# A change to a kernel

A Trainium2 kernel in Tile. Each change is traced through the code before it is run; then its result is given, and at the end why.

## The inputs

From the reference program:

~~~python
D_MODEL = 1024
BATCH = 1
SEQ = 256
DEPTH = 2
GRID_W = 64
CTX_LEN = 256
ROPE_THETA = 10000.0
NORM_EPS = 1e-6
SUBLN_EPS = 1e-5
LN_EPS = 1e-5
Q_BLOCK = 128
A_GROUPS = 8
A_WIDTH = D_MODEL // 2
A_GROUP_DIM = A_WIDTH // A_GROUPS
A_CHUNK = 128
B_HEADS = 4
B_HEAD_DIM = 64
B_V_DIM = 2 * B_HEAD_DIM
B_WIDTH = B_HEADS * B_V_DIM
B_QK = B_HEADS * 2 * B_HEAD_DIM
EVEN_IN = 3 * A_WIDTH + 2 * B_QK + 2 * B_WIDTH
EVEN_MIX = A_WIDTH + B_WIDTH
EVEN_SPLITS = (A_WIDTH, 2 * A_WIDTH, 3 * A_WIDTH, 3 * A_WIDTH + B_QK,
               3 * A_WIDTH + 2 * B_QK, 3 * A_WIDTH + 2 * B_QK + B_WIDTH)
C_HEADS = 8
C_NOPE = 128
C_ROPE = 64
C_V = 128
C_Q_RANK = 256
C_KV_RANK = 128
C_WIDTH = C_HEADS * C_V
ODD_IN = C_Q_RANK + C_KV_RANK + C_ROPE + C_WIDTH
ODD_SPLITS = (C_Q_RANK, C_Q_RANK + C_KV_RANK, C_Q_RANK + C_KV_RANK + C_ROPE)
N_EVEN = (DEPTH + 1) // 2
N_ODD = DEPTH // 2
F32 = jnp.float32
GLA_HEADS = 4
GLA_VW = D_MODEL // 2
GLA_DV = GLA_VW // GLA_HEADS
GLA_LORA = 16
def setup_inputs(seed=0):
    out = dict(first_inputs(seed))
    for name, value in second_inputs(seed + 1).items():
        if name != "x":
            out[name + "_2"] = value
    return out
def setup_inputs(seed=0):
    import zlib
    import numpy as np
    out = dict(_drawn_inputs(seed))
    spreads = {}
    factors = {'norm_w': 4.775,
     'ada_b': 3.534,
     'a_bs': 7.172,
     'a_ln_w': 7.886,
     'a_ln_b': 8.0,
     'b_lq1': 4.838,
     'b_lk1': 2.781,
     'b_lq2': 200.0,
     'b_lk2': 4.395,
     'b_subln_w': 6.906,
     'c_q_norm_w': 8.0,
     'c_kv_norm_w': 8.0,
     'gla_a_b_2': 4.827,
     'gla_norm_g_2': 4.761,
     'rwkv_w2_2': 8.0,
     'rwkv_a0_2': 3.099,
     'rwkv_k_k_2': 3.323,
     'rwkv_lnx_g_2': 2.803,
     'rwkv_lnx_b_2': 4.949}
    for name, (base, spread) in spreads.items():
        noise = np.random.default_rng([zlib.crc32(name.encode()), seed]).standard_normal(out[name].shape)
        drawn = base * np.exp(spread * noise) if base else spread * noise
        out[name] = __import__('jax').numpy.asarray(drawn.astype(out[name].dtype))
    for name, factor in factors.items():
        out[name] = (out[name] * factor).astype(out[name].dtype)
    return out
~~~

## The kernel

This version passes the check below. Parts that the changes do not touch are left out, as marked.

~~~python
import math
from contextlib import ExitStack, contextmanager
import numpy as np
import concourse.bass as bass
import concourse.bacc as bacc
import concourse.tile as tile
from concourse import mybir
from concourse.bass_utils import run_bass_kernel_spmd
F32 = mybir.dt.float32
F32R = mybir.dt.float32r
U32 = mybir.dt.uint32
F16 = mybir.dt.float16
AF = mybir.ActivationFunctionType
ALU = mybir.AluOpType
AX = mybir.AxisListType
PSUM = bass.MemoryType.PSUM
NOSYNC = mybir.DependencyInfo(mybir.DependencyClass.NoSync, mybir.DependencyReason.DATA)
P = 128
D = 1024
KB = 8
T = 256
def bc(ap, axis, n):
    shape = list(ap.shape)
    shape.insert(axis, n)
    return ap.unsqueeze(axis).to_broadcast(shape)
# ... lines 26 to 31 stand in the diff
MA = (0,)
MC = (0, 1, 3, 4, 6, 7)
MP = (1, 4, 7)
T0 = 1
HP = (1, 0, 1)
BS = 1
class After:
    def __init__(self, K, engine):
        self.K, self.engine = K, engine
    def __getattr__(self, op):
        def issue(*a, **k):
            r = getattr(self.engine, op)(*a, **k)
            self.K.tc.add_manual_dep(r.ins, self.K.lo_ins.name, NOSYNC, reason="weights before routing")
            return r
        return issue
class Halves:
    def __init__(self, *tiles):
        self.tiles = tiles
    def __getitem__(self, at):
        p, k, ts = at
        return self.tiles[k // 4][p, k % 4, ts]
class Ctx:
    def __init__(self, tc, i, o, st):
        self.tc, self.nc, self.i, self.o = tc, tc.nc, i, o
        pool = lambda name, bufs=1, **k: st.enter_context(tc.tile_pool(name=name, bufs=bufs, **k))
        self.cp = pool("cp")
        self.wp = pool("wp")
        self.ps = {}
        self.chain, self.last = False, None
        self.n_lo = 0
        self.held, self.holds = 0, {}
# ... lines 63 to 72 left out
        self.fc = self.cp.tile([P, KB], F32, name="fc")
        self.zero = self.cp.tile([P, KB], F32, name="zero")
# ... lines 75 to 77 left out
    def mm(self, *a, **k):
        ins = self.nc.tensor.matmul(*a, **k).ins
        if self.chain:
            if self.last is not None:
                self.tc.add_manual_dep(ins, self.last.name, NOSYNC, reason="order of the tensor engine")
            self.last = ins
# ... lines 84 to 87 left out
    def acc(self, name="acc"):
        return self.bank("acc", name)
    def aux(self, name="aux"):
        return self.bank("aux", name)
    @contextmanager
    def psum(self, **banks):
        with ExitStack() as st:
            old = dict(self.ps)
            for k, n in banks.items():
                self.ps[k] = st.enter_context(self.tc.tile_pool(name="ps_" + k, bufs=n, space=PSUM, reuse_waits="tile"))
            yield
            self.ps = old
# ... lines 100 to 103 left out
    def split(self, src, cols=1024):
        hi = self.wp.tile([P, 1024], F32R, tag="hi", name="hi", bufs=3)
        lo = self.wp.tile([P, 1024], F32R, tag="lo", name="lo", bufs=3)
        self.n_lo += 1
        e = self.nc.gpsimd if self.pool_lo and self.n_lo % self.pool_lo == 0 or self.held and HP[-self.held] else self.nc.vector
        self.split_to(hi[:, :cols], lo[:, :cols], src[:, :cols], e)
        return hi, lo
    def split_to(self, hi, lo, src, e=None):
        nc = self.nc
        nc.scalar.copy(hi, src)
        e = e or nc.vector
        self.lo_ins = e.tensor_sub(lo, src, hi.bitcast(F32)).ins
# ... lines 116 to 120 left out
    def unit(self, src, cols=1024):
        with self.tc.high_priority(AHEAD):
            return self.split(self.raw(src, cols), cols)
# ... lines 124 to 129 left out
    def to_fm(self, src, xh, xl, pool, mul, add):
        nc = self.nc
        for k in range(0, KB, 2):
# ... lines 133 to 146 left out
    def gemm_tm(self, xh, xl, tts, src, nchunk, evac, use="acc", us=(0, 1)):
        mm = self.nc.tensor.matmul
        for c in range(nchunk):
            acc = {}
            for u in us:
                hi, lo = self.unit(src[c, u])
                for tt in tts:
                    if u == us[0]:
                        acc[tt] = self.bank(use if isinstance(use, str) else use[tt], "acc")
                    a = acc[tt][:, :256]
                    ts = slice(tt * P, tt * P + P)
                    for k in range(4):
                        kk = u * 4 + k
                        ws = slice(k * 256, k * 256 + 256)
                        mm(a, xh[:, kk, ts], hi[:, ws], start=kk == us[0] * 4, stop=False)
                        mm(a, xh[:, kk, ts], lo[:, ws], start=False, stop=False)
                        mm(a, xl[:, kk, ts], hi[:, ws], start=False, stop=kk == us[-1] * 4 + 3)
                    if u == us[-1]:
                        evac(c, tt, a)
    def gemm_tm_steps(self, xh, xl, tts, src, evac):
        mm = self.nc.tensor.matmul
        units = [self.unit(src[u]) for u in range(2)]
        for tt in tts:
            a = self.acc()[:, :256]
            ts = slice(tt * P, tt * P + P)
            for kk in range(KB):
                hi, lo = units[kk // 4]
                ws = slice(kk % 4 * 256, kk % 4 * 256 + 256)
                mm(a, xh[:, kk, ts], hi[:, ws], start=kk == 0, stop=False)
                mm(a, xh[:, kk, ts], lo[:, ws], start=False, stop=False)
                mm(a, xl[:, kk, ts], hi[:, ws], start=False, stop=kk == 7)
                if kk % 2 and kk < 7:
                    yield
            evac(tt, a)
            yield
    def gemm_fm(self, xh, xl, cols, src, n, evac):
        for _ in self.gemm_fm_steps(xh, xl, cols, src, n, evac):
            pass
    def gemm_fm_steps(self, xh, xl, cols, src, n, evac):
        mm = self.nc.tensor.matmul
        w = cols.stop - cols.start
        for m in range(n):
            hi, lo = self.unit(src[m])
            a = self.acc()[:, :w]
            for k in range(KB):
                ws = slice(k * P, k * P + P)
                mm(a, hi[:, ws], xh[:, k, cols], start=k == 0, stop=False)
                mm(a, hi[:, ws], xl[:, k, cols], start=False, stop=False)
                mm(a, lo[:, ws], xh[:, k, cols], start=False, stop=k == KB - 1)
                if k < KB - 1:
                    yield
            evac(m, a)
# ... lines 199 to 244 left out
        cos, sin = half_tables(dim)
        c["rope_" + n] = np.stack([np.tile(cos.T, (P // (dim // 2), 1)),
                                   np.tile(np.concatenate([-sin.T, sin.T]), (P // dim, 1))], 1)
        c["perm_" + n] = swap_matrix(dim)
    c["later"] = b > a
    c["iota"] = np.tile(np.arange(P, dtype=np.float32), (P, 1))
    one2 = np.zeros((1, 32), np.float32)
    one2[0, :2] = 1.0
    c["one2"] = one2
    c = {k: np.ascontiguousarray(v, dtype=np.float32) for k, v in c.items()}
    for k in ("lev", "later"):
        c[k] = c[k].astype(np.uint32)
    return c
def tm_units(w):
    k, n = w.shape
    return w.reshape(2, 4, P, n // 256, 256).transpose(3, 0, 2, 1, 4).reshape(n // 256, 2, P, 1024)
def fm_units(w):
    k, n = w.shape
    return w.reshape(k // P, P, n // P, P).transpose(2, 1, 0, 3).reshape(n // P, P, k)
def cols_pf(v):
    return v.reshape(-1, P).T
def layout(I):
    L = {}
    L["x"] = I["x"].reshape(2, P, D)
    L["ctx"] = I["ctx"].reshape(2, P, D)
    ct = np.zeros((P, KB, 32), np.float32)
    ct[:, :, 0] = I["c"].reshape(KB, P).T
    ct[:, :, 1] = I["c_ctx"].reshape(KB, P).T
    L["ct"] = ct
    L["ada_w"] = np.stack([tm_units(I["ada_w"][l]) for l in range(2)])
    L["ada_b"] = I["ada_b"]
# ... lines 276 to 281 stand in the diff
    L["bs"] = I["a_bs"][0].T
    L["aln"] = np.stack([I["a_ln_w"][0], I["a_ln_b"][0]])
    L["lam"] = np.stack([I[k][0] for k in ("b_lq1", "b_lk1", "b_lq2", "b_lk2")])
    L["subln"] = I["b_subln_w"]
    L["ev_out"] = tm_units(I["even_w_out"][0])
    w = I["odd_w_in"][0]
    L["od_q"] = tm_units(w[:, :256])
    L["od_kv"] = fm_units(w[:, 256:384])
    L["od_kr"] = fm_units(np.concatenate([w[:, 384:448]] * 2, 1))
    L["od_z"] = fm_units(w[:, 448:])
    L["qnw"] = np.concatenate([cols_pf(I["c_q_norm_w"][0]), cols_pf(I["c_kv_norm_w"][0])], 1)
    w = I["c_wq_b"][0].reshape(2, P, 8, 192)
    w = np.concatenate([w[..., :P].reshape(2, P, 1024), w[..., P:].reshape(2, P, 512)], -1)
    L["wq"] = w.reshape(2, P, 3, 512).transpose(2, 1, 0, 3).reshape(3, P, 1024)
    w = I["c_wkv_b"][0].reshape(P, 8, 2, P)
    L["wkv"] = w.transpose(2, 0, 1, 3).reshape(2, P, 1024)
    L["od_out"] = tm_units(I["odd_w_out"][0])
    L["final_w"] = I["final_w"][None]
    L["final_wc"] = cols_pf(I["final_w"])
    w = I["even_w_in_2"][0]
    rw = 1552
    z = lambda n: np.zeros((D, n), np.float32)
    lora = np.concatenate([w[:, rw + 1536:rw + 1600], w[:, 1536:1552], z(48), w[:, rw + 1600:rw + 1696], z(32)], 1)
    L["e2_lora"] = fm_units(lora)
    L["e2_fm"] = np.concatenate([fm_units(w[:, rw + 512 * j:rw + 512 * j + 512]) for j in range(3)])
    L["e2_tm"] = tm_units(w[:, :1536])
    mu = I["rwkv_mu_2"][0]
    pad = lambda v, n: np.concatenate([v, np.zeros((n,) + v.shape[1:], np.float32)])
    L["mu"] = np.concatenate([cols_pf(mu[:1536]), pad(mu[1536:1600], 64)[:, None], pad(mu[1600:], 32)[:, None]], 1)
    rows = lambda v, at: pad(np.concatenate([np.zeros((at,) + v.shape[1:], np.float32), v]), P - at - v.shape[0])
    L["lw"] = np.concatenate([rows(I["rwkv_w2_2"][0], 0), rows(I["rwkv_a2_2"][0], 32), rows(I["rwkv_g2_2"][0], 0),
                              rows(I["gla_a_w2_2"][0], 64)], 1)
    L["w0"] = np.concatenate([I["rwkv_w0_2"], I["gla_a_b_2"]], 1)
    L["rcol"] = np.concatenate([cols_pf(v) for v in (I["rwkv_a0_2"][0], I["rwkv_k_k_2"][0], I["rwkv_k_a_2"][0],
                                                     I["rwkv_r_k_2"][0].reshape(-1), I["rwkv_lnx_g_2"][0],
# ... lines 317 to 328 left out
    L["peer_k"] = skz.reshape(2, P, 2048)
    L["peer_u"] = I["peer_u_2"].reshape(2, P, P, KB, P).transpose(0, 2, 4, 3, 1).reshape(2, P, P, D)
    L["peer_v"] = I["peer_v_2"].reshape(2, P, P, D).transpose(0, 2, 1, 3)
# ... lines 332 to 335 left out
def bcast_rows(ap, n=P):
    return ap.to_broadcast([n, ap.shape[-1]])
def body(tc, i, o, tap=None):
    with ExitStack() as st:
        K = Ctx(tc, i, o, st)
        nc = K.nc
        tap = tap or (lambda name, ap: None)
        xres = K.cp.tile([P, 2, D], F32, name="xres")
        first_block(K, xres, tap)
        second_block(K, xres, tap)
def ada(K, pool, sT, one2, layer, part, c):
    nc = K.nc
    a = K.bank("ext", "ada")
# ... lines 349 to 361 left out
def first_block(K, hl, tap):
    tc, nc, i = K.tc, K.nc, K.i
    mm = nc.tensor.matmul
    with ExitStack() as st:
        fp = st.enter_context(tc.tile_pool(name="fp", bufs=1))
        hc = fp.tile([P, 2, D], F32, name="hc")
        ht = [hl[:, 0, :], hl[:, 1, :], hc[:, 0, :], hc[:, 1, :]]
        sm = fp.tile([P, 64], F32, name="sm")
        sT = fp.tile([P, KB, 32], F32, name="sT")
        nc.sync.dma_start(sT, i["ct"])
        for t in range(2):
            nc.sync.dma_start(ht[t], i["x"][t])
            nc.sync.dma_start(ht[2 + t], i["ctx"][t])
# ... lines 375 to 380 left out
        nw = fp.tile([P, 2, KB], F32, name="nw")
# ... lines 382 to 387 left out
        s1 = fp.tile([P, 2, KB, 2], F32, name="s1")
        sh = fp.tile([P, 2, KB, 2], F32, name="sh")
        gate = fp.tile([P, 2, D], F32, name="gate")
        gate1 = fp.tile([P, D], F32, name="gate1")
        nc.scalar.activation(sT, sT, AF.Silu)
        def emit_ada(layer, part, c, R, after):
            def mm(*a, **k):
                ins = nc.tensor.matmul(*a, **k).ins
                if after is not None:
                    tc.add_manual_dep(ins, after.name, NOSYNC, reason="not to wait for the copy")
            if part < 2:
                ps = K.bank("ext", "adat")
# ... lines 400 to 408 left out
            else:
                ps = K.bank("ext", "adag")
# ... lines 411 to 413 left out
                if layer == 0:
                    nc.scalar.copy(gate[:, :, w], ps.rearrange("p (j d) -> p j d", j=2))
                else:
                    nc.scalar.copy(gate1[:, w], ps[:, :256])
        def ada_steps(pool, layer, parts):
            prev = None
            for c in range(4):
                for part in parts:
                    R, last = ada(K, pool, sT, one2, layer, part, c)
                    if prev:
                        emit_ada(*prev, last)
                    prev = layer, part, c, R
                    yield
            emit_ada(*prev, None)
        def rms_stats(src, n, rcol, eps, junk):
            nc.scalar.activation(junk, src, AF.Square, accum_out=sm[:, rcol:rcol + 1])
            nc.vector.tensor_scalar(sm[:, rcol:rcol + 1], sm[:, rcol:rcol + 1], 1.0 / n, eps, op0=ALU.mult, op1=ALU.add)
            K.rpow(sm[:, rcol:rcol + 1], sm[:, rcol:rcol + 1])
        def normalise(pool, done):
            xn = pool.tile([P, 4, D], F32, name="xn")
            for t in range(4):
                if done:
                    K.holds["p"] = rms_chunks(t)
                else:
                    rms_stats(ht[t], D, t, 1e-6, xn[:, t, :])
            for j in range(4):
                w = slice(j * 256, j * 256 + 256)
                for t in range(4):
                    if t % 2:
                        nc.scalar.mul(xn[:, t, w], ht[t][:, w], sm[:, t:t + 1])
                    else:
                        v = nc.vector.tensor_scalar(xn[:, t, w], ht[t][:, w], sm[:, t:t + 1], None, op0=ALU.mult).ins
                        if done and t >= TH:
                            K.behind(v, var[0])
                        K.holds["v"] = v
            K.held = HN if done else 0
            return xn
        def transposed(xn, k):
            ps = K.aux("xnT")
            for t in range(4):
                nc.tensor.transpose(ps[:, t * P:t * P + P], xn[:, t, k * P:k * P + P], K.ident)
            return ps
        def modulate(pool, layer, k, src, xh, xl):
            y = pool.tile([P, 512], F32, tag="mody", name="mody", bufs=2)
            for c in range(2):
                w = slice(c * T, c * T + T)
                g, b = s1[:, layer, k, c:c + 1], sh[:, layer, k, c:c + 1]
                if k % 3 == 2 or layer and k in MA:
                    nc.scalar.activation(y[:, w], src[:, w], AF.Identity, bias=b, scale=g)
                else:
                    v = nc.vector.tensor_scalar(y[:, w], src[:, w], g, b, op0=ALU.mult, op1=ALU.add).ins
                    if layer and k == HV:
                        K.holds["v"] = v
                    if not (layer and k in MC):
                        nc.scalar.activation(xh[:, k, w], src[:, w], AF.Identity, bias=b, scale=g)
            if k % 3 == 2 or layer and k in MC + MA:
                nc.scalar.copy(xh[:, k, :], y)
            e = nc.gpsimd if (k in MP if layer else k % 3 == 1) else nc.vector
            e.tensor_sub(xl[:, k, :], y, xh[:, k, :].bitcast(F32))
        var = [None]
        def rms_chunks(t):
            v = sm[:, t:t + 1]
            nc.vector.reduce_sum(v, sq4[:, t, :], axis=AX.X)
            var[0] = nc.vector.tensor_scalar(v, v, 1.0 / D, 1e-6, op0=ALU.mult, op1=ALU.add).ins
            return K.rpow(v, v).ins
        def square(t, c, pool):
            jk = pool.tile([P, 256], F32, tag="sqj", name="sqj", bufs=1)
            nc.scalar.activation(jk, ht[t][:, c * 256:c * 256 + 256], AF.Square, accum_out=sq4[:, t, c:c + 1])
        xp = st.enter_context(tc.tile_pool(name="xp", bufs=1))
        def xhl():
            return (xp.tile([P, KB, 512], F32R, tag="xh", name="xh"), xp.tile([P, KB, 512], F32R, tag="xl", name="xl"))
        def rope_fm(dst, src, sp):
            ps = K.aux("rot")
            mm(ps[:, :T], permax, src, start=True, stop=True)
            t1 = sp.tile([P, T], F32, tag="ropet", name="ropet", bufs=1)
            t2 = sp.tile([P, T], F32, tag="ropeu", name="ropeu", bufs=1)
            nc.gpsimd.tensor_mul(t1, src, rope[:, 0, :])
            nc.vector.tensor_mul(t2, ps[:, :T], rope[:, 1, :])
# ... lines 492 to 512 stand in the diff
            for k in range(KB):
                modulate(f2, 1, k, transposed(xn, k), xh, xl)
        with tc.tile_pool(name="f3", bufs=1, reuse_waits="tile") as f3:
            nc.sync.dma_start(K.fc, i["final_wc"])
            odd_layer(K, f3, xh, xl, xhl, ht, hc, rope_fm, gate1, square, tap)
        for t in range(2):
            K.holds["p"] = rms_chunks(t)
        for j in range(4):
            w = slice(j * 256, j * 256 + 256)
# ... lines 522 to 532 stand in the diff
    fa_ = ExitStack()
    fa = fa_.enter_context(tc.tile_pool(name="fa", bufs=1, reuse_waits="tile"))
    V = fa.tile([P, 4, 512], F32, name="V")
    ws = fa.tile([P, 8, P], F32, name="ws")
# ... lines 537 to 552 stand in the diff
        nc.vector.bn_stats(st6, V[:, t, :])
        nc.vector.bn_aggr(stat[:, t, 0:2], st6)
        nc.vector.tensor_scalar(stat[:, t, 1:2], stat[:, t, 1:2], 1e-5, None, op0=ALU.add)
        K.rpow(stat[:, t, 2:3], stat[:, t, 1:2])
        nc.vector.tensor_scalar(V[:, t, :], V[:, t, :], stat[:, t, 0:1], stat[:, t, 2:3], op0=ALU.subtract, op1=ALU.mult)
        nc.gpsimd.tensor_mul(V[:, t, :], V[:, t, :], aln[:, 0, :])
        nc.gpsimd.tensor_add(V[:, t, :], V[:, t, :], aln[:, 1, :])
    def mix_groups():
        for g in range(8):
            w = slice(g * 64, g * 64 + 64)
            ps = K.aux("mixed")[:, :256].rearrange("p (t d) -> p t d", t=4)
            mm(ps, ws[:, g, :], V[:, :, w], start=True, stop=True)
            nc.vector.scalar_tensor_tensor(U[:, :, w], ps, bs[:, g:g + 1], U[:, :, w], op0=ALU.add, op1=ALU.mult)
    def evac(c, t, a):
        seg, cc = divmod(c, 2)
        s = slice(cc * 256, cc * 256 + 256)
        if seg == 0:
            nc.scalar.activation(V[:, t, s], a, AF.Gelu)
            if cc == 1:
                gate_tile(t)
        elif seg == 1:
            nc.scalar.activation(U[:, t, s], a, AF.Gelu)
        elif seg == 2:
            z = f1.tile([P, 256], F32, tag="z", name="z", bufs=3)
            if c in FILL:
                nc.scalar.activation(z, a, AF.Tanh, scale=0.5)
                nc.vector.scalar_tensor_tensor(U[:, t, s], z, 1.0, U[:, t, s], op0=ALU.add, op1=ALU.mult)
                nc.vector.scalar_tensor_tensor(U[:, t, s], a, 0.5, U[:, t, s], op0=ALU.mult, op1=ALU.mult)
            else:
                nc.scalar.activation(z, a, AF.Silu)
                nc.vector.tensor_mul(U[:, t, s], U[:, t, s], z)
        elif seg == 3:
            nc.scalar.activation(ZB[:, t, s], a, AF.Silu)
            nc.vector.scalar_tensor_tensor(ZB[:, t, s].rearrange("p (h d) -> p h d", d=P),
                                           ZB[:, t, s].rearrange("p (h d) -> p h d", d=P), 0.8,
# ... lines 588 to 597 stand in the diff
            ada_step()
    nc.scalar.activation(lm[:, 0:2], lm[:, 0:2], AF.Exp)
    nc.vector.tensor_sub(lm[:, 2:3], lm[:, 0:1], lm[:, 1:2])
    nc.vector.tensor_scalar(lm[:, 2:3], lm[:, 2:3], 0.2, -1.0, op0=ALU.add, op1=ALU.mult)
    fa_.close()
    fb = tc.tile_pool(name="fb", bufs=1, reuse_waits="tile")
    fb_ = ExitStack()
    fb = fb_.enter_context(fb)
    heads = fb.tile([P, 2, 4, 512], F32R, name="heads")
    Q = [fb.tile([P, 2, 512], F32R, name="Q%d" % j) for j in range(2)]
    Kt = [fb.tile([P, 2, 2, 512], F32R, name="Kt%d" % j) for j in range(2)]
    H = [slice(0, 64), slice(64, 128)]
    def evac_qk(m, a):
        h = m % 4
        y = fb.tile([P, 512], F32, tag="qk", name="qk", bufs=2)
        nc.scalar.copy(y, a)
        rope_fm([(y[:, :T], slice(0, P))], y[:, :T], fb)
        for r in range(2):
            u, v = H[r], H[1 - r]
            if m < 4:
                q = Q[h % 2][:, r]
                nc.scalar.copy(q[u], y[u])
                nc.vector.tensor_sub(q[v], y[u], q[u].bitcast(F32))
            else:
                k, l = Kt[h % 2][:, r, 0], Kt[h % 2][:, r, 1]
                nc.scalar.copy(k[u], y[u])
                nc.vector.tensor_sub(l[u], y[u], k[u].bitcast(F32))
                if PK > 0:
                    nc.gpsimd.tensor_copy(k[v], k[u].bitcast(F32))
                else:
                    nc.scalar.copy(k[v], y[u])
# ... lines 629 to 632 left out
    ps_.close()
    ps_.enter_context(K.psum(**PS1))
    sc = fb.tile([P, 4, 4, 8], F32, name="sc")
    po = {}
    def scores(t, h):
# ... lines 638 to 643 left out
        for m in range(2):
            for j in range(2):
                mm(ps[m], Q[h % 2][:, m, t * P:t * P + P], Kt[h % 2][:, m, j, ks], start=j == 0, stop=j == 1)
            if t < 2:
                nc.vector.reduce_max(s4[:, m:m + 1], ps[m], axis=AX.X)
        if t >= 2:
            nc.vector.reduce_max(s4[:, 0:2], bank.rearrange("p (m k) -> p m k", m=2), axis=AX.X)
# ... lines 651 to 656 left out
        nc.vector.scalar_tensor_tensor(s4[:, 5:6], s4[:, 5:6], lm[:, 2:3], s4[:, 2:3], op0=ALU.mult, op1=ALU.mult)
# ... lines 658 to 673 left out
    def finish(h):
# ... lines 675 to 682 left out
        for t in range(4):
            nc.vector.scalar_tensor_tensor(ZB[:, t, w], po[h][:, t * P:t * P + P], sv[:, t, 6:7], ZB[:, t, w], op0=ALU.mult, op1=ALU.mult)
        mix_T(ZB, h, heads[:, 0], heads[:, 1])
    def mix_T(src, j, hi, lo):
# ... lines 687 to 689 left out
        K.split_to(hi[:, j, :], lo[:, j, :], ps)
    def project(h):
        for m in (4 + h, h):
            yield from K.gemm_fm_steps(xh, xl, slice(0, 512), i["ev_fm"][m:m + 1], 1, lambda _, a, m=m: evac_qk(m, a))
    for _ in project(0):
        pass
    done, at = [0], [0]
    def ahead():
        for h in range(1, 4):
            for j, _ in enumerate(project(h)):
# ... lines 700 to 702 left out
        for c in FILL:
            yield from K.gemm_tm_steps(xh, xl, range(4), i["ev_tm"][c], lambda t, a: evac(c, t, a))
    ahead = ahead()
    prev = None
    for h in range(4):
        while done[0] < h:
            next(ahead)
        for t in range(4):
            if (h, t) in ADA2:
                ada_step()
            e = scores(t, h)
            at[0] += 1
            for _ in range(GA[h]):
                next(ahead, None)
# ... lines 717 to 721 left out
            for _ in range(GB[h]):
                next(ahead, None)
    for _ in ahead:
        pass
    values(*prev)
    uh, ul = xhl()
    for j in range(4):
        mix_T(U, j, uh, ul)
    finish(3)
    def evac_out(c, t, a):
        s = slice(c * 256, c * 256 + 256)
        tmp = f1.tile([P, 256], F32, tag="z", name="z", bufs=3)
        nc.vector.tensor_mul(tmp, a, gate[:, t // 2, s])
        e = nc.vector if c == 3 else nc.gpsimd
        e.tensor_add(ht[t][:, s], ht[t][:, s], tmp)
        square(t, c, f1)
    K.gemm_tm(Halves(uh, heads[:, 0]), Halves(ul, heads[:, 1]), range(4), i["ev_out"], 4, evac_out, use=OUT)
    ps_.close()
    fb_.close()
def odd_layer(K, f3, xh, xl, xhl, ht, hc, rope_fm, gate1, square, tap):
    nc, i = K.nc, K.i
    mm = nc.tensor.matmul
# ... lines 744 to 763 left out
    ps_ = ExitStack()
    ps_.enter_context(K.psum(aux=4, acc=4))
    K.gemm_tm(xh, xl, range(2), i["od_q"], 1, evac_q)
# ... lines 767 to 778 left out
        mm(ps, K.ones, sq, start=True, stop=True)
# ... lines 780 to 784 left out
    def evac_kr(m, a):
        y = f3.tile([P, 512], F32, tag="y5", name="kr", bufs=2)
        nc.scalar.copy(y, a)
        rope_fm([(y[:, :T], slice(0, P))], y[:, :T], f3)
        K.split_to(Kr[:, 0], Kr[:, 1], y)
    K.gemm_fm(xh, xl, slice(0, 512), i["od_kr"], 1, evac_kr)
    def gates(m):
        def evac(_, a):
            nc.scalar.activation(Z[:, m, :], a, AF.Tanh, scale=0.5)
            nc.vector.scalar_tensor_tensor(Z[:, m, :], Z[:, m, :], 1.0, a, op0=ALU.add, op1=ALU.mult)
        K.gemm_fm(xh, xl, slice(0, T), i["od_z"][m:m + 1], 1, evac)
    def queries(m, hi, lo):
        a = K.acc()[:, :T]
        for k in range(2):
            w = slice(k * 512 + m % 4 * P, k * 512 + m % 4 * P + P)
            mm(a, hi[:, w], cqh[:, k, :], start=k == 0, stop=False)
            mm(a, hi[:, w], cql[:, k, :], start=False, stop=False)
            mm(a, lo[:, w], cqh[:, k, :], start=False, stop=k == 1)
# ... lines 803 to 807 left out
        rope_fm([(y, slice(0, P))], y, f3)
# ... lines 809 to 815 left out
    for n in range(6):
        if n % 2 == 0:
            wq = K.unit(i["wq"][(n // 2 + 2) % 3])
# ... lines 819 to 821 left out
    wk, wv = [K.unit(i["wkv"][u]) for u in range(2)]
# ... lines 823 to 829 left out
    def vals(t, j):
        a = K.acc()
        ts = slice(t * P, t * P + P)
        w = slice(j * 512, j * 512 + 512)
        mm(a, ckh[:, ts], wv[0][:, w], start=True, stop=False)
        mm(a, ckh[:, ts], wv[1][:, w], start=False, stop=False)
        mm(a, ckl[:, ts], wv[0][:, w], start=False, stop=True)
        nc.scalar.copy(Vv[:, t, w], a)
    ps_.close()
    ps_.enter_context(K.psum(**PS2))
# ... lines 840 to 846 left out
    def scores(h, t):
        ts = slice(t * P, t * P + P)
# ... lines 849 to 853 left out
        for j in range(2):
            mm(ps, Qr[:, h, ts], Kr[:, j], start=False, stop=j == 1)
        v = s4[:, h, t]
        nc.vector.reduce_max(v[:, 0:1], ps, axis=AX.X)
# ... lines 858 to 888 left out
    def evac_out(c, t, a):
# ... lines 890 to 892 left out
        nc.vector.tensor_add(ht[t][:, s], ht[t][:, s], tmp)
        square(t, c, f3)
    K.gemm_tm(xh, xl, range(2), i["od_out"], 4, evac_out, use=OU)
    ps_.close()
ALPHA = float((2 * 2) ** 0.25)
class Norm:
    def __init__(self, K, xres, n):
        nc = K.nc
        self.K, self.xres, self.n = K, xres, n
        tile_ = lambda shape, name: K.cp.tile(shape, F32, tag=name, name=name)
        self.gc, self.st, self.mv = tile_([P, 2 * KB], "lngc"), tile_([P, 2, 4, 6], "lnst"), tile_([P, 2, 4], "lnmv")
        nc.sync.dma_start(self.gc, K.i["lnc"][n])
    def load(self, g):
        self.g = g
        for j in range(2):
            self.K.nc.sync.dma_start(g[:, j, :], bcast_rows(self.K.i["ln"][self.n, j:j + 1, :]))
    def partial(self, t, w, acc):
        v = self.xres[:, t, w]
        self.K.nc.vector.scalar_tensor_tensor(v, v, ALPHA, acc, op0=ALU.mult, op1=ALU.add)
    def residual(self, t, w, acc, scale=ALPHA):
# ... lines 913 to 944 left out
    def apply(self, pool, xh, xl):
        nc, xres, mv, gc = self.K.nc, self.xres, self.mv, self.gc
        self.K.held, self.K.holds = HELD, {"v": self.shift, "p": self.root}
# ... lines 948 to 952 left out
        self.K.to_fm(lambda t: xres[:, t, :], xh, xl, pool, gc[:, :KB], gc[:, KB:])
# ... lines 954 to 959 left out
def second_block(K, xres, tap):
    tc, nc, i = K.tc, K.nc, K.i
    with ExitStack() as st:
        xp = st.enter_context(tc.tile_pool(name="xp2", bufs=1))
        def xhl():
            return (xp.tile([P, KB, T], F32R, tag="xh2", name="xh2"), xp.tile([P, KB, T], F32R, tag="xl2", name="xl2"))
# ... lines 966 to 968 left out
        ln, evac = norm(0)
        xh, xl = xhl()
        with tc.tile_pool(name="sw", bufs=1, reuse_waits="tile") as sw, K.psum(acc=4, aux=4):
            K.to_fm(lambda t: xres[:, t, :], xh, xl, sw, K.fc, K.zero)
            fw = sw.tile([P, D], F32, name="fw")
            nc.sync.dma_start(fw, bcast_rows(i["final_w"]))
            for t in range(2):
                nc.gpsimd.tensor_mul(xres[:, t, :], xres[:, t, :], fw)
        with tc.tile_pool(name="s0", bufs=1, reuse_waits="tile") as s0:
            mh, ml = even_mixer_2(K, s0, xh, xl, xhl, ln, tap)
        with K.psum(acc=4, aux=4):
            K.gemm_tm(mh, ml, range(2), i["e2_out"], 4, lambda c, t, a: ln.residual(t, slice(c * 256, c * 256 + 256), a, 1.0), us=(1,))
        pre, (ln, _) = ln, norm(1)
        with tc.tile_pool(name="p0", bufs=1, reuse_waits="tile") as p0:
            peer(K, p0, xres, 0, *xhl(), ln, tap, pre)
        pre, (ln, evac) = ln, norm(2)
        with tc.tile_pool(name="s3", bufs=1, reuse_waits="tile") as s3:
            mh, ml = dsa_mixer(K, s3, *xhl(), xhl, tap, pre)
        with K.psum(acc=4, aux=4):
            K.gemm_tm(mh, ml, range(2), i["o2_out"], 4, evac)
        pre, (ln, _) = ln, norm(3)
        with tc.tile_pool(name="p1", bufs=1, reuse_waits="tile") as p1:
            peer(K, p1, xres, 1, *xhl(), ln, tap, pre)
def dsa_mixer(K, sp, xh, xl, xhl, tap, pre=None):
    nc, i = K.nc, K.i
    mm = nc.tensor.matmul
# ... lines 995 to 1000 left out
    ps_ = ExitStack()
    ps_.enter_context(K.psum(acc=2, po=2, aux=3, ext=1))
    if pre:
        with K.tc.tile_pool(name="fm3", bufs=1, reuse_waits="tile") as fm:
# ... lines 1005 to 1022 left out
    K.pool_lo = 4
    K.gemm_tm(xh, xl, range(2), i["o2_tm"], 1, evac_v)
    if pre:
        pre.gain()
    def evac(m, a):
        n = "a" if m < 9 else "i"
        y = sp.tile([P, T], F32, tag="y", name="y", bufs=3)
        nc.scalar.copy(y, a)
        ps = K.bank("ext", "rot")
        mm(ps[:, :T], perm[n], y, start=True, stop=True)
        u = sp.tile([P, T], F32, tag="u", name="u", bufs=2)
        nc.gpsimd.tensor_mul(y, y, rope[n][:, 0, :])
        nc.vector.tensor_mul(u, ps[:, :T], rope[n][:, 1, :])
        if m < 10:
            d = Q[:, m, :] if m < 8 else (Kt if m == 8 else Ki)
            nc.vector.tensor_add(d, y, u)
        else:
            for r in range(2):
                hs = slice(r * 64, r * 64 + 64)
                nc.vector.tensor_add(Qi[hs, 2 * (m - 10) + r, :], y[hs], u[hs])
    def project(m):
        K.gemm_fm(xh, xl, slice(0, T), i["o2_fm"][m:m + 1], 1, lambda _, a: evac(m, a))
    bias = []
    def select(t):
        w = (t + 1) * P
        ts = slice(t * P, t * P + P)
        sc = sp.tile([P, T], F32, tag="score", name="score", bufs=2)[:, :w]
        for h in range(8):
            ps = K.aux("ix")
            mm(ps[:, :w], Qi[:, h, ts], Ki[:, :w], start=True, stop=True)
# ... lines 1053 to 1060 left out
        for _ in range(8):
# ... lines 1062 to 1068 left out
    mh, ml = xhl()
    st = sp.tile([P, 2, 8, 4], F32, name="st")
    scale = 128.0 ** -0.5
    def attend(t, g):
        w = (t + 1) * P
        ts = slice(t * P, t * P + P)
        pr = []
        for q in range(4):
            h = 4 * g + q
            ps = K.bank("po", "lg")
            mm(ps[:, :w], Q[:, h, ts], Kt[:, :w], start=True, stop=True)
# ... lines 1080 to 1082 left out
            nc.vector.reduce_max(v[:, 0:1], e, axis=AX.X)
# ... lines 1084 to 1096 left out
        K.split_to(mh[:, 4 * g:4 * g + 4, ts], ml[:, 4 * g:4 * g + 4, ts], po.rearrange("p (q s) -> p q s", q=4))
# ... lines 1098 to 1107 left out
    ps_.close()
    K.pool_lo = 0
    return mh, ml
ADA_STEPS = range(10)
PS1 = dict(acc=2, s=2, aux=2, po=1, ext=1)
# ... lines 1113 to 1115 left out
PS2 = dict(acc=4, aux=2, po=2)
# ... lines 1117 to 1133 left out
def peer(K, pool, xres, layer, xh, xl, ln, tap, pre=None):
    nc, i = K.nc, K.i
    mm = K.mm
# ... lines 1137 to 1145 left out
    S = [carve(2048) for _ in range(2)]
# ... lines 1147 to 1150 left out
    pa_.enter_context(K.psum(acc=3))
    px_.enter_context(K.psum(aux=5))
    if pre:
        with K.tc.tile_pool(name="fm%d" % layer, bufs=1, reuse_waits="tile") as fm:
# ... lines 1155 to 1157 left out
    gp = gp_.enter_context(K.tc.tile_pool(name="gate%d" % layer, bufs=1, reuse_waits="tile"))
# ... lines 1159 to 1181 left out
    def route(t):
        sm = small[t]
        m, ix = sm["m"], sm["ix"].bitcast(U32)
# ... lines 1185 to 1188 left out
        cand = sm["cand"]
# ... lines 1190 to 1194 left out
        best, pos = sm["best"], sm["pos"].bitcast(U32)
# ... lines 1196 to 1199 left out
        pa, pb, px = sm["pa"], sm["pb"], sm["px"]
# ... lines 1201 to 1218 left out
        z = sm["z"]
# ... lines 1220 to 1222 left out
        V.reduce_sum(z[:, 8:16], b3, axis=AX.X)
# ... lines 1224 to 1226 left out
        h16 = sm["pos"].bitcast(F16)[:, :P]
        V.tensor_copy(h16, best)
        V.tensor_copy(sm["gh"], h16)
        V.tensor_sub(best, best, sm["gh"])
# ... lines 1231 to 1233 left out
        for c, (p, o) in enumerate(((pa, "i1"), (pb, "i2"))):
# ... lines 1235 to 1242 left out
            V.tensor_reduce(sm[o].rearrange("p (h s) -> p h s", h=8), eq, axis=AX.X, op=ALU.add)
            yield 2.2
        ps = K.aux("it")
        for n, src in enumerate((sm["i1"], sm["i2"], sm["gh"], best)):
# ... lines 1247 to 1263 left out
    def gate(t, n):
# ... lines 1265 to 1275 left out
    U = {}
    def h_block(b, between=None, ahead=0):
        for j in range(b, min(b + ahead + 1, P)):
            if j not in U:
                U[j] = K.unit(i["peer_u"][layer, j])
        hi, lo = U.pop(b)
        a = K.acc("h")[:, :T]
        for k in range(KB):
            ws = slice(k * P, k * P + P)
            mm(a, hi[:, ws], xh[:, k, :], start=k == 0, stop=False)
            mm(a, hi[:, ws], xl[:, k, :], start=False, stop=False)
            mm(a, lo[:, ws], xh[:, k, :], start=False, stop=k == KB - 1)
# ... lines 1288 to 1297 left out
    def out_block(op, acc, *blocks):
        ops = []
        for b in blocks:
            hi, lo = K.unit(i["peer_v"][layer, b])
# ... lines 1302 to 1304 left out
            ops.append((b, hi, lo, ch, cl))
        order = [(0, j, x) for x in ops for j in range(2)] + [(1, j, x) for j in range(2) for x in ops]
        for t, j, (b, hi, lo, ch, cl) in order:
            ts = slice(t * P, t * P + P)
            w = slice(j * 512, j * 512 + 512)
            mm(acc[t][j], ch[:, ts], hi[:, w], start=b == 0, stop=False)
            mm(acc[t][j], ch[:, ts], lo[:, w], start=False, stop=False)
            mm(acc[t][j], cl[:, ts], hi[:, w], start=False, stop=b == P - 1)
    with pa_:
        with px_:
# ... lines 1315 to 1319 left out
            def between(k):
                if n < start:
                    return
                for _ in range(HOTS.count(k)):
# ... lines 1324 to 1326 left out
                for _ in range(GATES.count(k)):
                    if td[0] < T and td[1] - td[0] >= LEAD:
                        gate(td[0], n)
                        td[0] += 1
            K.chain, K.last = True, None
            while td[0] < T:
# ... lines 1333 to 1338 left out
                while bg and budget > 0:
                    c = next(bg[0], None)
# ... lines 1341 to 1347 left out
        tap("n", n)
# ... lines 1349 to 1352 left out
        with K.psum(aux=4), K.tc.tile_pool(name="out%d" % layer, bufs=1, reuse_waits="tile") as op:
# ... lines 1354 to 1377 left out
def even_mixer_2(K, sp, xh, xl, xhl, ln, tap):
    nc, i = K.nc, K.i
    mm = nc.tensor.matmul
# ... lines 1381 to 1405 left out
    nc.sync.dma_start(gnorm, bcast_rows(i["gnorm"]))
    nc.vector.tensor_scalar(gnorm, gnorm, 0.5, None, op0=ALU.mult)
    ps_, mem_ = ExitStack(), ExitStack()
    ps_.enter_context(K.psum(acc=4, aux=4))
    pp = mem_.enter_context(K.tc.tile_pool(name="prep", bufs=1, reuse_waits="tile"))
# ... lines 1411 to 1481 left out
    def rwkv_f(f, r, k, v):
# ... lines 1483 to 1492 left out
        kk, kp, sq = kk4[:, f, :], tmp("kp"), tmp("sq")
# ... lines 1494 to 1496 left out
        nc.gpsimd.tensor_mul(at, kk, Wx)
# ... lines 1498 to 1500 left out
        nc.gpsimd.tensor_mul(kk, kk, ag[:, f, :])
        nc.vector.tensor_mul(Bt[:, f, :], kk, iW)
# ... lines 1503 to 1508 left out
        for t in range(2):
            ts = slice(t * P, t * P + P)
            ps = K.aux("tok")
            for n, src in enumerate((at[:, ts], Bt[:, f, ts], Kt[:, f, ts], v[:, ts])):
# ... lines 1513 to 1518 left out
    for n, m in enumerate((4, 5, 6, 7, 0, 8, 1, 9, 2, 10, 3, 11)):
        K.gemm_fm(xh, xl, slice(0, T), i["e2_fm"][m:m + 1], 1, lambda _, a, m=m: evac_rw(m, a))
        if n == 0:
            low_rank()
    ps_.close()
    mem_.close()
    ps_.enter_context(K.psum(acc=3, aux=2, po=2, ext=1))
    dp = mem_.enter_context(K.tc.tile_pool(name="delta", bufs=1, reuse_waits="tile"))
# ... lines 1527 to 1530 left out
    XX = dp.tile([P, 4, 512], F32, name="XX")
    X = [quad(XX[:, j, :]) for j in range(4)]
# ... lines 1533 to 1538 left out
    def system(j, t, g):
        ts = slice(t * P, t * P + P)
        N = dp.tile([P, 4, P], F32, tag="N", name="N", bufs=2)
        pn = K.acc("N")
        for q in range(4):
# ... lines 1544 to 1547 left out
            mm(ps[:, :256], Bt[:, f, ts], ar, start=True, stop=True)
            mm(ps[:, 256:], Kt[:, f, ts], ar, start=True, stop=True)
# ... lines 1550 to 1553 left out
            mm(pn[:, q * P:q * P + P], AR[:, f, t, hh, 0, :], Bt[:, f, ts], start=True, stop=True)
        nc.vector.tensor_tensor(N, quad(pn), bc(nmask, 1, 4), op=ALU.mult)
        nc.gpsimd.tensor_copy(X[j], bc(K.ident, 1, 4))
        nc.vector.copy_predicated(X[j], bc(lev[:, 0, 0, :], 1, 4), N)
# ... lines 1558 to 1564 left out
    def level(l):
        for j in range(4):
            p1 = K.aux("t1")
            for q in range(4):
                mm(p1[:, q * P:q * P + P], NT[j][:, q, :], X[j][:, q, :], start=True, stop=True)
            nc.scalar.copy(T1[j], quad(p1))
        for j in range(4):
            if l < 5:
# ... lines 1573 to 1575 left out
                nc.vector.copy_predicated(X[j], bc(lev[:, l, 0, :], 1, 4), quad(p2))
# ... lines 1577 to 1587 left out
        py = K.acc("yv")
# ... lines 1589 to 1641 left out
        py = K.aux("ys")
# ... lines 1643 to 1654 left out
    bank = lambda n: K.bank("ext", n)
    def evac_gla(c, t, a):
# ... lines 1657 to 1660 left out
        elif c == 1:
# ... lines 1662 to 1681 left out
            ts = slice(t * P, t * P + P)
            v = ps.rearrange("p (n f s) -> p n f s", n=2, f=2)
            for hh in range(2):
                hs = slice(hh * 64, hh * 64 + 64)
                nc.scalar.copy(qT[hs, :, hh, ts], v[hs, 0])
            nc.scalar.copy(kT[:, :, ts], v[:, 1])
# ... lines 1688 to 1714 left out
    def gla_out(t):
        po = K.bank("po", "go")
        pa = bank("gA")
        for h in range(4):
            f, hh = divmod(h, 2)
            ts = slice(t * P, t * P + P)
            mm(pa[:, h * P:h * P + P], kT[:, f, ts], qT[:, f, hh, ts], start=True, stop=True)
# ... lines 1722 to 1737 left out
    mh, ml = xhl()
# ... lines 1739 to 1748 left out
    def group_norm(t):
        ts = slice(t * P, t * P + P)
# ... lines 1751 to 1768 left out
        nc.vector.tensor_mul(v, quad(ps), G[:, :, ts])
        nc.vector.tensor_add(v, v, BN[:, :, ts])
        K.split_to(mh[:, 4:8, ts], ml[:, 4:8, ts], v)
    def out_half():
        K.pool_lo = PLO
        K.gemm_tm(mh, ml, range(2), i["e2_out"], 4, lambda c, t, a: ln.partial(t, slice(c * 256, c * 256 + 256), a), use=OH, us=(0,))
    def gla_gemm():
        K.gemm_tm(xh, xl, range(2), i["e2_tm"], 6, evac_gla, use="po")
# ... lines 1777 to 1806 left out
    K.pool_lo = PLO2
    group_norm(1)
    ps_.close()
    mem_.close()
    return mh, ml
def kernel(**inputs):
# ... lines 1813 to 1820 left out
    return r.results[0]["out_0"].reshape(1, T, D)
~~~

## The check

Each version is built for the chip and then run in the instruction-level simulator with its race detector on. The run must end, and the outputs must be finite and agree with the reference within bounds. A version can fail by a data race, a semaphore race, a deadlock, NaN or inf, wrong values, a read of memory that it has not written, or a refusal by the build. The simulator fills memory that was never written with NaN and refuses most reads of bytes that still belong to an earlier tile. Tile gives a tile its slot at its first write; tiles of one tag take their slots in the order in which the code first writes them, while other ready work may be reordered; a deadlock over slots is found when the kernel is built.

## Change 1, to the kernel above

~~~diff
--- before.py
+++ after.py
@@ -26,6 +26,7 @@
 AHEAD = 300
 HELD = 3
 HF = 3
+PS0 = dict(acc=4, aux=2, ext=2)
 HN = 3
 HV = 1
 TH = 2
@@ -276,6 +277,7 @@
     L["norm_w"] = np.stack([cols_pf(I["norm_w"][l]) for l in range(2)])
     w = I["even_w_in"][0]
     seg = lambda j: w[:, 512 * j:512 * j + 512]
+    L["ev_first"] = seg(1).reshape(4, 2, P, 512).transpose(0, 2, 1, 3).reshape(4, P, 1024)
     L["ev_tm"] = np.concatenate([tm_units(seg(j)) for j in (1, 0, 2, 6, 5)])
     L["ev_fm"] = np.concatenate([fm_units(seg(j)) for j in (3, 4)])
     L["ws"] = I["a_ws"][0].transpose(2, 0, 1)
@@ -492,21 +494,38 @@
             for d, r in dst:
                 nc.vector.tensor_add(d, t1[r], t2[r])
         xh, xl = xhl()
-        with tc.tile_pool(name="f0", bufs=1, reuse_waits="tile") as f0, K.psum(aux=4, ext=4):
-            xn = normalise(f0, False)
-            xt = f0.tile([P, KB, 512], F32, name="xt")
-            for k in range(KB):
-                nc.scalar.copy(xt[:, k, :], transposed(xn, k))
-            for _ in ada_steps(f0, 0, (0, 1)):
-                pass
-            for k in range(KB):
-                modulate(f0, 0, k, xt[:, k, :], xh, xl)
+        def begin(xt, acc, evac, loads):
+            def product(kk, hi, lo):
+                ws = slice(kk % 2 * 512, kk % 2 * 512 + 512)
+                for t in range(4):
+                    ts = slice(t * P, t * P + P)
+                    mm(acc[t], xh[:, kk, ts], hi[:, ws], start=kk == 0, stop=False)
+                    mm(acc[t], xh[:, kk, ts], lo[:, ws], start=False, stop=False)
+                    mm(acc[t], xl[:, kk, ts], hi[:, ws], start=False, stop=kk == 7)
+                    if kk == 7:
+                        for c in range(2):
+                            evac(c, t, acc[t][:, c * 256:c * 256 + 256])
+            with tc.tile_pool(name="f0", bufs=1, reuse_waits="tile") as f0:
+                xn = normalise(f0, False)
+                for k in range(KB):
+                    nc.scalar.copy(xt[:, k, :], transposed(xn, k))
+                terms = ada_steps(f0, 0, (0, 1))
+                next(terms)
+                for n in range(4):
+                    next(terms)
+                    next(terms, None)
+                    unit = K.unit(i["ev_first"][n])
+                    if n == 3:
+                        loads()
+                    for k in (2 * n, 2 * n + 1):
+                        modulate(f0, 0, k, xt[:, k, :], xh, xl)
+                        product(k, *unit)
         with tc.tile_pool(name="f1", bufs=1, reuse_waits="tile") as f1:
             steps = [s for l, parts in ((0, (2,)), (1, (0, 1, 2))) for s in [ada_steps(f1, l, parts)]]
             def ada_step():
                 while steps and next(steps[0], True):
                     steps.pop(0)
-            even_layer(K, f1, xh, xl, xhl, ht, sm, rope_fm, gate, ada_step, square, tap)
+            even_layer(K, f1, xh, xl, xhl, ht, sm, rope_fm, gate, ada_step, square, begin, tap)
         xh, xl = xhl()
         with tc.tile_pool(name="f2", bufs=1, reuse_waits="tile") as f2, K.psum(aux=4):
             xn = normalise(f2, True)
@@ -522,11 +541,11 @@
             K.holds["v"] = nc.vector.tensor_scalar(ht[0][:, w], ht[0][:, w], sm[:, 0:1], None, op0=ALU.mult).ins
             nc.scalar.mul(ht[1][:, w], ht[1][:, w], sm[:, 1:2])
         K.held = HF
-def even_layer(K, f1, xh, xl, xhl, ht, sm, rope_fm, gate, ada_step, square, tap):
+def even_layer(K, f1, xh, xl, xhl, ht, sm, rope_fm, gate, ada_step, square, begin, tap):
     tc, nc, i = K.tc, K.nc, K.i
     mm = nc.tensor.matmul
-    U = f1.tile([P, 4, 512], F32, name="U")
-    ZB = f1.tile([P, 4, 512], F32, name="ZB")
+    xt = f1.tile([P, 8, 512], F32, name="xt")
+    U, ZB = xt[:, :4], xt[:, 4:]
     BV = f1.tile([P, 4, 512], F32, name="BV")
     subln = f1.tile([P, P], F32, name="subln")
     lm = f1.tile([P, 8], F32, name="lm")
@@ -537,16 +556,6 @@
     bs = fa.tile([P, 8], F32, name="bs")
     aln = fa.tile([P, 2, 512], F32, name="aln")
     lamt = fa.tile([P, 4, 64], F32, name="lamt")
-    nc.sync.dma_start(ws, i["ws"])
-    nc.sync.dma_start(bs, i["bs"])
-    for j in range(2):
-        nc.sync.dma_start(aln[:, j, :], bcast_rows(i["aln"][j:j + 1, :]))
-    nc.sync.dma_start(subln, bcast_rows(i["subln"]))
-    for j in range(4):
-        nc.sync.dma_start(lamt[:, j, :], bcast_rows(i["lam"][j:j + 1, :]))
-    for j in range(2):
-        nc.vector.tensor_mul(lamt[:, 2 * j, :], lamt[:, 2 * j, :], lamt[:, 2 * j + 1, :])
-        nc.vector.reduce_sum(lm[:, j:j + 1], lamt[:, 2 * j, :], axis=AX.X)
     stat = fa.tile([P, 4, 8], F32, name="stat")
     def gate_tile(t):
         st6 = fa.tile([P, 6], F32, tag="st6", name="st6", bufs=2)
@@ -588,10 +597,23 @@
                                            bc(subln, 1, 2), op0=ALU.mult, op1=ALU.mult)
         else:
             nc.scalar.copy(BV[:, t, s], a)
+    def loads():
+        nc.sync.dma_start(ws, i["ws"])
+        nc.sync.dma_start(bs, i["bs"])
+        for j in range(2):
+            nc.sync.dma_start(aln[:, j, :], bcast_rows(i["aln"][j:j + 1, :]))
+        nc.sync.dma_start(subln, bcast_rows(i["subln"]))
+        for j in range(4):
+            nc.sync.dma_start(lamt[:, j, :], bcast_rows(i["lam"][j:j + 1, :]))
+        for j in range(2):
+            nc.vector.tensor_mul(lamt[:, 2 * j, :], lamt[:, 2 * j, :], lamt[:, 2 * j + 1, :])
+            nc.vector.reduce_sum(lm[:, j:j + 1], lamt[:, 2 * j, :], axis=AX.X)
     ps_ = ExitStack()
-    ps_.enter_context(K.psum(acc=4, aux=3, ext=1))
+    ps_.enter_context(K.psum(**PS0))
+    begin(xt, [K.acc() for t in range(4)], evac, loads)
     for c in (c for c in range(10) if c not in FILL):
-        K.gemm_tm(xh, xl, range(4), i["ev_tm"][c:c + 1], 1, lambda _, t, a, c=c: evac(c, t, a))
+        if c > 1:
+            K.gemm_tm(xh, xl, range(4), i["ev_tm"][c:c + 1], 1, lambda _, t, a, c=c: evac(c, t, a))
         if c == 3:
             mix_groups()
         if c in ADA_STEPS:
~~~

### Trace

1. The hunks in order.
   - Hunk 1 adds `PS0 = dict(acc=4, aux=2, ext=2)`.
   - Hunk 2 adds the DRAM input `ev_first`, cut from `seg(1)`.
   - Hunk 3 replaces the block with `f0` and its PSUM pools by `begin`, which runs the normalise, transposes, layer-0 ada steps, modulation and the first product. It moves `xt` out of `f0`.
   - Hunk 4 adds the `begin` parameter and makes `U, ZB = xt[:, :4], xt[:, 4:]` over one `f1` tile.
   - Hunk 5 removes the constant loads at the head of `even_layer`.
   - Hunk 6 puts them into `loads()`, opens `PS0`, calls `begin`, and skips the gemm for `c` 0 and 1.

2. PSUM banks. `PS0` sums to 4+2+2 = 8, and the Trainium skill's PSUM page gives 8 banks per partition. The old `f0` pools (aux=4, ext=4) filled all 8 and are gone, so nothing else is open. `begin` relies on `K.ps`, which `ps_.enter_context(K.psum(**PS0))` sets just before the call. This closes.

3. Layout of `ev_first`. `seg(1)` is 1024×512. `reshape(4, 2, P, 512)` gives row = 256n + 128j + p; the transpose makes (n, p, j, col), flattened to 1024 columns. So unit n holds K block 2n in columns 0..511 and 2n+1 in 512..1023. `product` takes `kk % 2 * 512`: kk=0 reads 0..511 of unit 0, kk=5 reads 512..1023 of unit 2, kk=7 reads 512..1023 of unit 3. All agree.
   `ev_tm` lists segments as (1, 0, 2, 6, 5), so its chunks 0 and 1 are also `seg(1)`. The skipped gemms for `c` 0 and 1 are exactly what `begin` computes. The declaration of inputs from `L` lies in omitted lines of `kernel`.

4. Is every scale and shift written before `modulate` reads it? `ada_steps(f0, 0, (0, 1))` yields eight times, and each call emits the terms of the call before.
   - The lone `next(terms)` runs ada(c0,p0) and emits nothing.
   - n=0: the two calls run ada(c0,p1) and emit (c0,p0), then ada(c1,p0) and emit (c0,p1). Then `modulate` takes k=0,1.
   - n=2: calls 6 and 7 emit (c2,p0) and (c2,p1). k=4,5 follow.
   - n=3: call 8 runs ada(c3,p1) and emits (c3,p0). The ninth call, guarded by `next(terms, None)`, leaves the loop and emits (c3,p1). k=6,7 follow.
   A chunk is 256 columns, which are two blocks of 128, so chunk c feeds k=2c and 2c+1. The exact stores of `emit_ada` are left out, but each `adat` tile holds only one chunk. The writes come before the reads in the code.

5. The accumulators. `[K.acc() for t in range(4)]` takes four tiles from four slots. Their first writes are in `product(0)` in order t=0..3, so slot order matches. Each product is [128, 512], since `hi[:, ws]` is 512 wide: 512 fp32 is 2 KiB, one bank. `start=kk == 0` clears once per bank, and each t owns its bank for all eight kk, so a `start` in ext or aux cannot clear another group's bits. The last matmul at kk=7 has `stop`. `vals` uses the same 512-wide shape on a whole acc tile.
   Could the later gemm for c=2 need a fifth acc slot while four are held? It needs one released, and the release follows the two `evac` reads of `acc[t]`, which depend only on earlier code. No wait turns back.

6. The ext and aux pools. Per ada step, one `ada` tile and one `adat` tile come in code order. `ada` is read out to R before a slot is wanted again, and `emit_ada`'s matmuls carry only an order edge to the preceding ada's last matmul, which is earlier. Two slots suffice for that chain. `transposed` is copied out by `nc.scalar.copy` at each k, so two aux slots cycle eight times. `mix_groups` reads each aux bank before the tile is needed again. This closes.

7. Weight slots. `hi` and `lo` have three slots. Could a unit from `ev_first` be held while later units need its slot? Unit n is created after both ada calls of trip n, and its eight groups of matmuls are all emitted in that same trip, before the next `next(terms)`. The products wait on `modulate`, which waits on emitted terms, which wait on earlier code only. Every dependence points back in code order, so the high priority of `unit` cannot form a cycle. `K.held` is 0 here, since `normalise(f0, False)` ends with `K.held = HN if done else 0`.

8. The alias of `xt` with `U` and `ZB`. `xt[:, k, :]` is written for all eight k by the transposes' copies before any modulate. `U` is k 0..3, `ZB` k 4..7. First overwrites: `evac` segment 1 at c=2,3 writes `U`, and segment 3 writes `ZB`, both after `begin` returns. The last read of `xt` is `modulate` at k=7. Both names slice one tile, so the write-after-read is a tracked dependence. During `begin` itself `evac` is called only with c 0 and 1, which is `seg == 0`: it writes `V`, not `U`. So no live part of `xt` is destroyed. Shapes match the old tiles, and slicing a slice is what `ht[t][:, w]` does already.

9. `gate_tile` inside `begin`. At kk=7, `evac(1, t, ...)` calls `gate_tile(t)`, which reads `aln`. Are those bytes loaded? `loads()` is called at n=3 before `modulate` and `product`, so the DMA writes precede the reads. Both halves of `V[:, t, :]` are written, c=0 then c=1, before `bn_stats`. `stat`, `aln` and `V` exist when `begin` is called, and `loads` is defined above the call.

10. Other moved loads. `ws` and `bs` are first read in `mix_groups` at c=3, `subln` in segment 3, and `lm` at the `Exp` after the loop. All follow `loads()`. The removed block had no waits of its own to lose.

11. Closures. `begin` reads `xh, xl` from `first_block`; they are rebound only by `xh, xl = xhl()` after `even_layer` returns, so the call sees the same tiles that `even_layer` receives. `mm` is `first_block`'s plain matmul, as the `mm` inside `emit_ada` is local.

12. Modulation against products. `modulate` for k=1 writes `xh[:, 1, :]` while products of k=0 may read `xh[:, 0, ts]`: disjoint. Each product reads a block written by the `modulate` just above it.

13. Space. `f0` now sits above `f1` and `fa`. `fa` is V 8 + ws 4 + aln 4 + lamt 1 KiB and small tiles, about 17.2; `f0` is xn 16 + mody 4 KiB + R, so about 38 to 41 together. After `fa_.close()`, `fb` holds at least heads 16 + Q 8 + Kt 16 + qk 4 + rope temporaries 2 KiB, about 46, over the same `f1`. `f1` does not grow: `xt` is 16 KiB, as `U` plus `ZB` were. Over `f1`, the peak stays in `fb`.

14. Engine conflicts. ACT reads `acc[t]` while TensorE goes on to `acc[t+1]`, another bank; both `evac` reads of one bank are on ACT. The PSUM page's same-bank collision does not arise.

15. Weighing. No step left a fault. The riskiest new access is the reuse of `xt` as `U` and `ZB`, closed by `evac`'s `seg == 0` branch for c 0 and 1 and by the single tile behind both names. Next are the ada terms consumed chunk by chunk, closed by `next(terms, None)`; the stores there are unseen. The forecast is a pass.

Verdict before the run: it passes the check (chance of passing: 88 in 100).

### Result

The version passed the check.

## Why change 1 passed

A near version read memory that it had not written, or went out of bounds:

~~~text
RuntimeError: Attempt to read data for sbuf tensor aln_120 (id: 36) accessed memory that's uninitialized
~~~

From that version to this one:

~~~diff
--- before.py
+++ after.py
@@ -495,5 +495,5 @@
                 nc.vector.tensor_add(d, t1[r], t2[r])
         xh, xl = xhl()
-        def begin(xt, acc, evac):
+        def begin(xt, acc, evac, loads):
             def product(kk, hi, lo):
                 ws = slice(kk % 2 * 512, kk % 2 * 512 + 512)
@@ -516,4 +516,6 @@
                     next(terms, None)
                     unit = K.unit(i["ev_first"][n])
+                    if n == 3:
+                        loads()
                     for k in (2 * n, 2 * n + 1):
                         modulate(f0, 0, k, xt[:, k, :], xh, xl)
@@ -596,17 +598,18 @@
         else:
             nc.scalar.copy(BV[:, t, s], a)
+    def loads():
+        nc.sync.dma_start(ws, i["ws"])
+        nc.sync.dma_start(bs, i["bs"])
+        for j in range(2):
+            nc.sync.dma_start(aln[:, j, :], bcast_rows(i["aln"][j:j + 1, :]))
+        nc.sync.dma_start(subln, bcast_rows(i["subln"]))
+        for j in range(4):
+            nc.sync.dma_start(lamt[:, j, :], bcast_rows(i["lam"][j:j + 1, :]))
+        for j in range(2):
+            nc.vector.tensor_mul(lamt[:, 2 * j, :], lamt[:, 2 * j, :], lamt[:, 2 * j + 1, :])
+            nc.vector.reduce_sum(lm[:, j:j + 1], lamt[:, 2 * j, :], axis=AX.X)
     ps_ = ExitStack()
     ps_.enter_context(K.psum(**PS0))
-    begin(xt, [K.acc() for t in range(4)], evac)
-    nc.sync.dma_start(ws, i["ws"])
-    nc.sync.dma_start(bs, i["bs"])
-    for j in range(2):
-        nc.sync.dma_start(aln[:, j, :], bcast_rows(i["aln"][j:j + 1, :]))
-    nc.sync.dma_start(subln, bcast_rows(i["subln"]))
-    for j in range(4):
-        nc.sync.dma_start(lamt[:, j, :], bcast_rows(i["lam"][j:j + 1, :]))
-    for j in range(2):
-        nc.vector.tensor_mul(lamt[:, 2 * j, :], lamt[:, 2 * j, :], lamt[:, 2 * j + 1, :])
-        nc.vector.reduce_sum(lm[:, j:j + 1], lamt[:, 2 * j, :], axis=AX.X)
+    begin(xt, [K.acc() for t in range(4)], evac, loads)
     for c in (c for c in range(10) if c not in FILL):
         if c > 1:
~~~

The easiest place to break was the moved load of `aln`. `begin` now runs the first product, and at `kk == 7` it calls `evac(c, t, ...)`; for `c == 1` in segment 0 that reaches `gate_tile(t)`, which reads `aln[:, 0, :]` and `aln[:, 1, :]` through `nc.gpsimd.tensor_mul` and `nc.gpsimd.tensor_add`. The DMA writes of `aln` must therefore be issued in the code before `begin`'s last trip reaches that product. The lines `if n == 3:` and `loads()` stand ahead of `product(k, *unit)` for k=6 and 7, so the writes come first and Tile orders the reads behind them.

The near version called `begin(xt, [K.acc() for t in range(4)], evac)` and only afterwards issued the DMA into `aln`. There `gate_tile` read bytes with no earlier write, and the message names exactly that tensor: `aln_120` "accessed memory that's uninitialized". The rule comes from the code and the message: Tile builds a read's dependence from writes already traced, so a later write cannot supply it. Of the other tensors in `loads()`, `ws`, `bs`, `subln` and `lm` are first read after `begin` returns, and `lamt` is read only in that block, behind its own loads, so they were not exposed by that order.

On a chip. No chip run of this version is shown, and a pass in the simulator leaves that open.

The trace in hindsight. Step 9 decided it: it found `gate_tile` inside `begin` and closed it with `loads()` at n=3, the very order the near version lacked. Step 13's figure for `fa` holds: `V` is 8 KiB, `ws` [P, 8, P] 4, `aln` 4 and `lamt` 1, so 17 plus `bs`, `stat` and `st6`. Its sum "about 38 to 41 together" is an estimate, since R's size is not printed. Steps 4 and 6 rested on left-out lines of `ada` and `emit_ada`, and step 3 on the omitted input declarations; the pass settles all three for the simulator.

To carry over. When a change moves a computation earlier, follow its evacuation callbacks to every constant tile they read, and check that each tile's load is issued in the code before that first read.
